# A change to a kernel

A Trainium2 kernel in raw Bass. Each change is traced through the code before it is run; then its result is given, and at the end why.

## The inputs

From the reference program:

~~~python
D_MODEL = 1024
BATCH = 1
SEQ = 1024
DEPTH = 1
DEC_BATCH = 1
DEC_SEQ = 256
PAST_LEN = 128
CHUNK = 128
A_WIDTH = 1024
A_GROUPS = 8
A_GROUP_DIM = A_WIDTH // A_GROUPS
N_HEADS = 8
QK_NOPE_DIM = 128
QK_ROPE_DIM = 64
QK_HEAD_DIM = QK_NOPE_DIM + QK_ROPE_DIM
V_HEAD_DIM = 128
Q_LORA_RANK = 256
KV_LORA_RANK = 128
ROPE_THETA = 10000.0
Q_BLOCK = 128
N_EXPERTS = 16
EXPERT_FF = 1024
CAPACITY_FACTOR = 2
NORM_EPS = 1e-6
OFF_UV = 0
OFF_CQ = OFF_UV + 2 * A_WIDTH
OFF_CKV = OFF_CQ + Q_LORA_RANK
OFF_KR = OFF_CKV + KV_LORA_RANK
OFF_GA = OFF_KR + QK_ROPE_DIM
OFF_GB = OFF_GA + D_MODEL
IN_COLS = OFF_GB + D_MODEL
kernel_name = "hybrid_gmlp_mla_ec_encoder"
_drawn_inputs = setup_inputs
def setup_inputs(seed: int = 0) -> dict:
    key = jax.random.key(seed)
    ks = jax.random.split(key, 24)
    def nrm(k, shape, fan_in):
        return jax.random.normal(k, shape, jnp.float32) * (fan_in ** -0.5)
    def gain(k, shape):
        return 1.0 + 0.02 * jax.random.normal(k, shape, jnp.float32)
    L = DEPTH
    return {
        "x_prompt": jax.random.normal(ks[0], (BATCH, SEQ, D_MODEL), jnp.float32),
        "x_sample": jax.random.normal(ks[1], (DEC_BATCH, DEC_SEQ, D_MODEL), jnp.float32),
        "norm1_g": gain(ks[2], (L, D_MODEL)),
        "w_in": nrm(ks[3], (L, D_MODEL, IN_COLS), D_MODEL),
        "v_norm_g": gain(ks[4], (L, A_WIDTH)),
        "w_spatial": nrm(ks[5], (L, A_GROUPS, CHUNK, CHUNK), CHUNK),
        "b_spatial": gain(ks[6], (L, A_GROUPS, CHUNK)),
        "w_a_out": nrm(ks[7], (L, A_WIDTH, D_MODEL), A_WIDTH),
        "q_norm_g": gain(ks[8], (L, Q_LORA_RANK)),
        "w_uq": nrm(ks[9], (L, Q_LORA_RANK, N_HEADS * QK_HEAD_DIM), Q_LORA_RANK),
        "kv_norm_g": gain(ks[10], (L, KV_LORA_RANK)),
        "w_ukv": nrm(ks[11], (L, KV_LORA_RANK, N_HEADS * (QK_NOPE_DIM + V_HEAD_DIM)), KV_LORA_RANK),
        "q_head_g": gain(ks[12], (L, QK_HEAD_DIM)),
        "k_head_g": gain(ks[13], (L, QK_HEAD_DIM)),
        "w_b_out": nrm(ks[14], (L, N_HEADS * V_HEAD_DIM, D_MODEL), N_HEADS * V_HEAD_DIM),
        "w_out": nrm(ks[15], (L, D_MODEL, D_MODEL), D_MODEL),
        "norm2_g": gain(ks[16], (L, D_MODEL)),
        "w_router": nrm(ks[17], (L, D_MODEL, N_EXPERTS), D_MODEL),
        "w_gate": nrm(ks[18], (L, N_EXPERTS, D_MODEL, EXPERT_FF), D_MODEL),
        "w_up": nrm(ks[19], (L, N_EXPERTS, D_MODEL, EXPERT_FF), D_MODEL),
        "w_down": nrm(ks[20], (L, N_EXPERTS, EXPERT_FF, D_MODEL), EXPERT_FF),
    }
def setup_inputs(seed=0):
    import zlib
    import numpy as np
    out = dict(_drawn_inputs(seed))
    spreads = {}
    factors = {'norm1_g': 2.998,
     'v_norm_g': 5.293,
     'b_spatial': 5.695,
     'q_norm_g': 8.0,
     'kv_norm_g': 8.0,
     'q_head_g': 8.0,
     'k_head_g': 8.0,
     'norm2_g': 3.229}
    for name, (base, spread) in spreads.items():
        noise = np.random.default_rng([zlib.crc32(name.encode()), seed]).standard_normal(out[name].shape)
        drawn = base * np.exp(spread * noise) if base else spread * noise
        out[name] = __import__('jax').numpy.asarray(drawn.astype(out[name].dtype))
    for name, factor in factors.items():
        out[name] = (out[name] * factor).astype(out[name].dtype)
    return out
~~~

## The kernel

This version passes the check below. Parts that the changes do not touch are left out, as marked.

~~~python
from contextlib import ExitStack
import concourse.bass as bass
from concourse import mybir
F32 = mybir.dt.float32
F32R = mybir.dt.float32r
U32 = mybir.dt.uint32
ALU = mybir.AluOpType
ACT = mybir.ActivationFunctionType
AX_X = mybir.AxisListType.X
P = 128
D = 1024
KD = D // P
TP, TS = 1024, 256
T = TP + TS
NCH = T // P
NCH_P = TP // P
BLOCKS = [(0, 512), (512, 512), (1024, 256)]
BANK = 512
H = 8
# ... lines 20 to 31 left out
G_C, G_V, G_U, G_GATE, G_A, G_B, G_OUT = 0, 4, 12, 20, 36, 44, 52
def build(nc, x_p, x_s, norm1_g, w_in, v_norm_g, w_spatial, b_spatial, w_a_out, q_norm_g, w_uq,
# ... lines 34 to 36 left out
    with ctx:
        def sem(name):
            return ctx.enter_context(nc.semaphore(name))
        def sb(stack, name, shape, dt=F32):
            return stack.enter_context(nc.sbuf_tensor(name, shape, dt))
        def f32(ap):
            return ap.bitcast(F32)
        v_d = nc.dram_tensor("v_d", [KD, P, T], F32).ap()
        u_d = nc.dram_tensor("u_d", [KD, P, T], F32).ap()
# ... lines 46 to 52 stand in the diff
        def bank(b, n=BANK, w=1):
            return PS[:, b * BANK:b * BANK + n * w]
        def lin_set(j, b):
            o = 3 * BANK * j + BLOCKS[b][0]
            return PS[:, o:o + BLOCKS[b][1]]
# ... lines 58 to 97 left out
        w_hi = sb(ctx, "w_hi", [P, 2, KD, P], F32R)
        w_lo = sb(ctx, "w_lo", [P, 2, KD, P], F32R)
        stg = sb(ctx, "stg", [P, 2, T])
        gt = sb(ctx, "gt", [P, 2, T])
        region_a = 2 * KD * T * 4
        with ExitStack() as s:
            act_hi = sb(s, "act_hi", [P, KD, T], F32R)
            act_lo = sb(s, "act_lo", [P, KD, T], F32R)
            with ExitStack() as s2:
                x_in = sb(s2, "x_in", [P, NCH, D])
                xn = sb(s2, "xn", [P, 2, D])
                htmp = sb(s2, "htmp", [P, 2, KD, P])
            with ExitStack() as s2:
                tab_q = sb(s2, "tab_q", [P, T])
                cq_hi = sb(s2, "cq_hi", [P, 2, T], F32R)
                cq_lo = sb(s2, "cq_lo", [P, 2, T], F32R)
                ckv = sb(s2, "ckv", [P, T])
                krf = sb(s2, "krf", [P, T])
                sq_kr = sb(s2, "sq_kr", [P, T])
                ckv_hi = sb(s2, "ckv_hi", [P, T], F32R)
                ckv_lo = sb(s2, "ckv_lo", [P, T], F32R)
# ... lines 119 to 130 left out
                with ExitStack() as s3:
# ... lines 132 to 135 left out
                    ak_hi = sb(s3, "ak_hi", [P, P], F32R)
                    ak_lo = sb(s3, "ak_lo", [P, P], F32R)
                    kf = sb(s3, "kf", [P, T])
                    diag = sb(s3, "diag", [P, T])
# ... lines 140 to 146 stand in the diff
                with ExitStack() as s3:
                    xs_p = sb(s3, "xs_p", [P, D])
                    xs_s = sb(s3, "xs_s", [CAP_S, D])
                    xT_hi = sb(s3, "xT_hi", [P, KD, P], F32R)
# ... lines 151 to 163 left out
                x2_end = sb(s2, "x2_room", [P, NCH, D])
                g2b = sb(s2, "g2b", [P, D])
                wr = sb(s2, "wr", [P, KD, E])
                lg = sb(s2, "lg", [P, NCH, E])
                aff = sb(s2, "aff", [P, NCH, E])
                affT = sb(s2, "affT", [E, T])
                topv = sb(s2, "topv", [E, 2, P])
                topi = sb(s2, "topi", [E, 2, P], U32)
                topf = sb(s2, "topf", [E, 2, P])
                gates = sb(s2, "gates", [P, 2, E])
                rows = sb(s2, "rows", [P, 3, E], U32)
# ... lines 175 to 190 left out
        h2, h2T = w_raw[:, :, :, :], gt[:, :, 0:D]
        tab_k, sq_v = gt[:, 0, :], gt[:, 1, :]
        ut = gt[:, 0, :]
        sq_q, sq_qr, sq_k = stg[:, 0, :], gt[:, 0, :], gt[:, 1, :]
        rt1, rt2 = stg[0:ROPE, 1, :], prob[:, :, :].rearrange("p a n -> p (a n)")[0:ROPE, 0:T]
        rt3 = diag[0:ROPE, :]
        names = """consts params n1_ssq n1_small n1_xn n1_tr n1_h n1_hi n1_lo
# ... lines 198 to 204 stand in the diff
            r_in rt_pe0 r_ssq r_small r_h r_t r_hT r_exp r_dve y_out h_out0 h_out1 a_t a_T tk rt_pe rows_s
            e_in0 e_in1 e_in2 e_in3 e_hi e_lo e_pe g_ap g_as u_ap u_as d_ap d_as
           ix_g ix_s gath tx_pe txs_pe xh_act xl_dve xs_dve silu_p silu_s mul_p mul_s th_pe ths_pe hh_act
            hl_dve hs_dve ob_act ob_dve scat passed_pool passed_pe""".split()
# ... lines 209 to 215 stand in the diff
        w_in_s = [S["w_in0"], S["w_in1"]]
        stored = [S["stored0"], S["stored1"]]
# ... lines 218 to 224 stand in the diff
            return pe.matmul(out, ll, rh, start=False, stop=last)
        w_in_v = w_in.rearrange("(k p) n -> p k n", p=P)
        x_view = [x_p.rearrange("(c p) d -> p c d", p=P), x_s.rearrange("(c p) d -> p c d", p=P)]
        def w_tile(kind, m):
# ... lines 229 to 248 left out
        def run_frames(eng, frame):
            frame(0)
            frame(1)
            with eng.Fori(2, E - 1) as e:
# ... lines 253 to 255 left out
        PE_STEPS, ACT_STEPS, DVE_STEPS = 17, 11, 17
        block = ctx.enter_context(nc.Block())
        @block.sync
        def _(sp):
# ... lines 260 to 272 stand in the diff
                sp.dma_start(x_in[:, 2 * n:2 * n + 2], src).then_inc(x_in_s[n], 16)
            sp.dma_start(w_raw[:, 0], w_in_v[:, :, OFF_CQ:OFF_CQ + P]).then_inc(w_in_s[0], 16)
            sp.dma_start(w_raw[:, 1], w_in_v[:, :, OFF_CQ + P:OFF_CQ + 2 * P]).then_inc(w_in_s[1], 16)
            for dst, src in ((g1c, norm1_g.rearrange("(k p) -> p k", p=P)),
# ... lines 277 to 283 left out
                sp.dma_start(dst, src, allow_slow_non_contiguous=True).then_inc(S["params"], 16)
            sp.wait_ge(S["w_lo_s"], 1)
            sp.dma_start(w_raw[:, 0], w_in_v[:, :, OFF_CQ + 2 * P:OFF_CQ + 3 * P]).then_inc(w_in_s[0], 16)
            sp.wait_ge(S["w_lo_s"], 2)
# ... lines 288 to 292 left out
            for kind, g0 in (("v", G_V), ("u", G_U)):
                with sp.Fori(0, KD // 2) as i:
                    for j in range(2):
                        load_w(g0 + 2 * i + j, j, w_tile(kind, 2 * i + j))
            for j in range(2):
                sp.wait_ge(stored[j], 16 * KD)
            sp.wait_ge(S["c_dve"], 21)
            with sp.Fori(0, KD) as i:
# ... lines 301 to 305 left out
                sp.wait_ge(S["sp_y"], at("sp_y", 3 * i))
                sp.dma_start(ut, u_d[i]).then_inc(S["sp_uin"], 16)
                sp.dma_start(bb[:], b_spatial[bass.ds(i, 1), :].to_broadcast([P, P])).then_inc(S["sp_bin"], 16)
                sp.dma_start(vg, v_norm_g.rearrange("(k p o) -> k p o", p=P, o=1)[i]).then_inc(S["sp_bin"], 16)
# ... lines 310 to 318 stand in the diff
                    load_w(G_A + 2 * i + j, j, w_tile("a", 2 * i + j))
                    sp.wait_ge(S["evac"], 3 * (G_A - 1) + 3 * (2 * i + j))
                    sp.dma_start(gt[:, j, :], g_d[2 * i + j]).then_inc(gt_in[j], 16)
            uq = w_uq.rearrange("(k p) n -> p k n", p=P)
            sp.wait_ge(S["evac"], 3 * G_A)
            with sp.Fori(0, H) as h:
                sp.wait_ge(S["ap_pe"], at("ap_pe", PE_STEPS * h))
                sp.dma_start(aq_raw[:, :, 0:HEAD], uq[:, :, bass.ds(h * HEAD, HEAD)]).then_inc(S["aw_in"], 16)
                sp.dma_start(aq_raw[:, :, 192:224], uq[:, :, bass.ds(h * HEAD + (NOPE + 32), 32)]).then_inc(S["aw_in"], 16)
                sp.dma_start(aq_raw[:, :, 224:256], uq[:, :, bass.ds(h * HEAD + NOPE, 32)]).then_inc(S["aw_in"], 16)
# ... lines 329 to 358 stand in the diff
            sp.dma_start(y_p.rearrange("(c p) d -> p c d", p=P), x2[:, 0:NCH_P]).then_inc(S["y_out"], 16)
            sp.dma_start(y_s.rearrange("(c p) d -> p c d", p=P), x2[:, NCH_P:NCH]).then_inc(S["y_out"], 16)
            sp.wait_ge(S["blk"], 3 * (G_OUT + KD))
            mats = {"g": w_gate, "u": w_up, "d": w_down}
# ... lines 363 to 373 left out
        def _(pool):
# ... lines 375 to 384 left out
            with pool.Fori(0, NCH // 2) as i:
                for j in range(2):
                    pool.wait_ge(S["n1_hi"], 2 * i + (j + 1))
                    pool.tensor_tensor(act_lo[:, :, bass.ds((2 * i + j) * P, P)], htmp[:, j],
                                       f32(act_hi[:, :, bass.ds((2 * i + j) * P, P)]),
                                       ALU.subtract).then_inc(S["n1_lo"], 1)
            def split(g, j, loads):
                pool.wait_ge(w_in_s[j], 16 * loads)
                pool.wait_ge(S["blk"], 3 * (g - 1)) if not isinstance(g, int) or g > 1 else None
                settled()
                pool.tensor_scalar(w_hi[:, j], w_raw[:, j], 1.0, 0.0, ALU.mult, ALU.add).then_inc(S["w_hi_s"], 1)
                pool.wait_ge(S["w_hi_s"], g + 1)
                pool.tensor_tensor(w_lo[:, j], w_raw[:, j], f32(w_hi[:, j]), ALU.subtract).then_inc(S["w_lo_s"], 1)
            for g in range(4):
                split(g, g % 2, [1, 1, 2, 4][g])
            def split_loop(g0):
                with pool.Fori(0, KD // 2) as i:
                    for j in range(2):
                        split(g0 + 2 * i + j, j, i + (g0 // 2 + 1 + 2 * j))
            split_loop(G_V)
            split_loop(G_U)
            with pool.Fori(0, KD) as i:
                split(G_GATE + 2 * i, 0, i + (G_GATE // 2 + 1))
                split(G_GATE + 2 * i + 1, 1, i + (G_GATE // 2 + 3))
            split_loop(G_A)
            with pool.Fori(0, H) as h:
                pool.wait_ge(S["aw_in"], 64 * h + 64)
                settled()
                pool.tensor_scalar(aq_hi[:], aq_raw[:], 1.0, 0.0, ALU.mult, ALU.add).then_inc(S["aw_hi"], 1)
                pool.tensor_scalar(ak_hi[:], akv_raw[:, 0:P], 1.0, 0.0, ALU.mult, ALU.add).then_inc(S["aw_hi"], 1)
                pool.wait_ge(S["aw_hi"], at("aw_hi", 2 * h + 2))
                pool.tensor_tensor(aq_lo[:], aq_raw[:], f32(aq_hi[:]), ALU.subtract).then_inc(S["aw_lo"], 1)
                pool.tensor_tensor(ak_lo[:], akv_raw[:, 0:P], f32(ak_hi[:]), ALU.subtract).then_inc(S["aw_lo"], 1)
            split_loop(G_B)
            split_loop(G_OUT)
# ... lines 420 to 431 left out
            def scatter(e):
# ... lines 433 to 439 left out
                pool.indirect_dma_start(y_p, bass.IndirectOffsetOnAxis(ap=ixs_p[:, 0:1], axis=0), ob_p[:], None,
                                        compute_op=ALU.add).then_inc(S["scat"], 16)
                pool.indirect_dma_start(y_s, bass.IndirectOffsetOnAxis(ap=ixs_s[:, 0:1], axis=0), ob_s[:], None,
                                        compute_op=ALU.add).then_inc(S["scat"], 16)
# ... lines 444 to 458 left out
        def _(pe):
            pe.wait_ge(S["consts"], 4)
            with pe.Fori(0, NCH // 2) as i:
# ... lines 462 to 466 left out
            def lin(g, j, between=None):
                pe.wait_ge(S["w_lo_s"], g + 1)
                if not isinstance(g, int) or g > 1:
                    pe.wait_ge(S["evac"], 3 * (g - 1))
                for b, (t0, tn) in enumerate(BLOCKS):
                    for k in range(KD):
                        last = mm3(pe, lin_set(j, b), w_hi[:, j, k], w_lo[:, j, k],
                                   act_hi[:, k, t0:t0 + tn], act_lo[:, k, t0:t0 + tn], k == 0, k == KD - 1)
                    last.then_inc(S["blk"], 1)
                    if between:
                        between(b)
            def lin_loop(g0, between=None):
                with pe.Fori(0, KD // 2) as i:
                    for j in range(2):
                        lin(g0 + 2 * i + j, j, (lambda b: between(i, j, b)) if between else None)
            pe.wait_ge(S["n1_lo"], NCH)
            for g in range(4):
                lin(g, g % 2)
            lin_loop(G_V)
            for n, (src, need, sem_) in enumerate(((rs_v, 4, "c_dve"), (krf, 5, "c_dve"), (acc_v, KD, "v_acc"))):
                pe.wait_ge(S[sem_], need)
                for b, (t0, tn) in enumerate(BLOCKS):
# ... lines 489 to 491 left out
                    pe.matmul(bank(6 + q % 2, tn), ones[:], src[:, t0:t0 + tn], start=True,
                              stop=True).then_inc(S["c_sta"], 1)
            lin_loop(G_U)
            pe.wait_ge(S["c_stev"], 9)
            with pe.Fori(0, KD) as i:
                def gating(j, b):
                    t0, tn = BLOCKS[b]
# ... lines 499 to 513 left out
                    else:
# ... lines 515 to 517 left out
                            pe.wait_ge(S["sp_act"], at("sp_act", 3 * i + (b - 1)))
                        o = bank(7 - b % 2)
                        for c in range(tn // P):
                            last = pe.matmul(o[:, c * P:(c + 1) * P], vtok[:, t0 + c * P:t0 + (c + 1) * P],
                                             wsT[:], start=True, stop=True)
# ... lines 523 to 530 stand in the diff
                def dve(n):
                    pe.wait_ge(S["ap_dve"], at("ap_dve", DVE_STEPS * h + n))
                def acts(n):
                    pe.wait_ge(S["ap_act"], at("ap_act", ACT_STEPS * h + n))
                def column_sums(out, parts):
                    for c in range(NCH):
                        for n, src in enumerate(parts):
                            last = pe.matmul(out[:, c:c + 1], src[:, c * P:(c + 1) * P], ones[0:src.shape[0], 0:1],
                                             start=(n == 0), stop=(n == len(parts) - 1))
                    last.then_inc(S["ap_pe"], 1)
                def project_q(half, j):
                    for b, (t0, tn) in enumerate(BLOCKS):
                        for k in range(2):
                            w = slice(half * P, half * P + P)
                            last = mm3(pe, lin_set(j, b), aq_hi[:, k, w], aq_lo[:, k, w],
                                       cq_hi[:, k, t0:t0 + tn], cq_lo[:, k, t0:t0 + tn], k == 0, k == 1)
                        last.then_inc(S["ap_pe"], 1)
                pe.wait_ge(S["aw_lo"], at("aw_lo", 2 * h + 2))
                pe.wait_ge(S["tl_dve"], at("tl_dve", NCH * h))
                for b, (t0, tn) in enumerate(BLOCKS):
                    mm3(pe, lin_set(1, b), ak_hi[:], ak_lo[:], ckv_hi[:, t0:t0 + tn],
                        ckv_lo[:, t0:t0 + tn], True, True).then_inc(S["ap_pe"], 1)
# ... lines 553 to 559 left out
                for b, (t0, tn) in enumerate(BLOCKS):
                    pe.matmul(lin_set(0, b), ones[:], diag[:, t0:t0 + tn], start=True,
                              stop=True).then_inc(S["ap_pe"], 1)
                dve(7)
                for b, (t0, tn) in enumerate(BLOCKS):
# ... lines 565 to 567 left out
                    last.then_inc(S["ap_pe"], 1)
# ... lines 569 to 573 left out
                def scores(c):
                    k0, kn = keys(c)
# ... lines 576 to 579 left out
                    for o in range(0, kn, BANK):
                        n = min(BANK, kn - o)
                        k = slice(k0 + o, k0 + o + n)
# ... lines 583 to 597 left out
                def values(b):
                    t0, tn = BLOCKS[b]
                    k0, kn = keys(t0 // P)
                    pe.wait_ge(S["tl_dve"], at("tl_dve", NCH * h + (t0 + tn) // P))
                    pe.wait_ge(S["ov_act"], at("ov_act", 3 * h + max(b - 1, 0)))
                    for k in range(kn // P):
                        v = slice(k0 + k * P, k0 + (k + 1) * P)
                        last = mm3(pe, bank(6 + b % 2, tn), v_hi[:, v], v_lo[:, v], pt_hi[:, k, 0:tn],
                                   pt_lo[:, k, 0:tn], k == 0, k == kn // P - 1)
                    last.then_inc(S["pv_pe"], 1)
                for c in range(NCH + 2):
                    if c < NCH:
                        scores(c)
                    if c in (6, 10):
                        values(c // 4 - 1)
# ... lines 613 to 621 stand in the diff
                    pe.wait_ge(S["evac"], 3 * (2 * i + (G_OUT + j)) + (d + 1))
                    s = 3 * (2 * i + j) + d
                    pe.wait_ge(S["x2_dve"], at("x2_dve", s - 1))
                    for c in range(tn // P):
# ... lines 626 to 632 stand in the diff
                pe.wait_ge(S["r_hT"], n + 1)
                for k in range(KD):
                    last = pe.matmul(bank(6)[:, n * E:(n + 1) * E], h2T[:, n % 2, k * P:(k + 1) * P], wr[:, k],
                                     start=(k == 0), stop=(k == KD - 1))
# ... lines 637 to 653 left out
            for n, src in enumerate((topv[:, 0], topv[:, 1], topf[:, 0], topf[:, 1])):
                pe.transpose(bank(3)[:, n * E:(n + 1) * E], src, ident[0:E, 0:E]).then_inc(S["rt_pe"], 1)
# ... lines 656 to 683 left out
            def frame(e):
                is0, is1, is_last = (isinstance(e, int) and e == v for v in (0, 1, E))
                for n, (kind, ee, kk, q, slot) in enumerate(pieces(e)):
# ... lines 687 to 733 left out
        def _(act):
# ... lines 735 to 742 left out
            with act.Fori(0, NCH // 2) as i:
                for j in range(2):
                    act.wait_ge(S["n1_h"], 2 * i + (j + 1))
                    act.activation(act_hi[:, :, bass.ds((2 * i + j) * P, P)], htmp[:, j], ACT.Copy).then_inc(S["n1_hi"], 1)
            dst = [ct[:, 0, :], ct[:, 1, :], ckv[:], ct[:, 2, :]]
            act.wait_ge(S["n1_lo"], NCH)
            for g in range(4):
                for b, (t0, tn) in enumerate(BLOCKS):
                    act.wait_ge(S["blk"], 3 * g + b + 1)
                    act.activation(dst[g][:, t0:t0 + tn], lin_set(g % 2, b), ACT.Copy).then_inc(S["evac"], 1)
            def evac(g, j, func, out, uses, guard=None):
                for b, (t0, tn) in enumerate(BLOCKS):
                    act.wait_ge(S["blk"], 3 * g + (b + 1))
                    if b == 0:
                        if uses is not None:
                            act.wait_ge(stored[j], 16 * uses)
                        if guard is not None:
                            guard()
                    act.activation(stg[:, j, t0:t0 + tn], lin_set(j, b), func).then_inc(S["evac"], 1)
                act.wait_ge(S["evac"], 3 * g + 3)
                act.dma_start(out, stg[:, j, :]).then_inc(stored[j], 16)
            for j in range(2):
                evac(G_V + j, j, ACT.Gelu, v_d[j], None)
            with act.Fori(1, KD // 2) as i:
                for j in range(2):
                    evac(2 * i + (G_V + j), j, ACT.Gelu, v_d[2 * i + j], i,
                         lambda: act.wait_ge(S["v_acc"], 2 * i + (j - 1)))
            rs = [rs_v, krf, rs_v]
            for n in range(3):
                for b, (t0, tn) in enumerate(BLOCKS):
# ... lines 773 to 779 left out
            for m in range(2):
                act.wait_ge(S["c_dve"], 9 + m)
                act.activation(cq_hi[:, m], ct[:, m, :], ACT.Copy, scale=gqn[:, m:m + 1]).then_inc(S["c_act"], 1)
            act.wait_ge(S["c_dve"], 13)
            act.activation(ckv_hi[:], ckv[:], ACT.Copy).then_inc(S["c_act"], 1)
            with act.Fori(0, KD // 2) as i:
                for j in range(2):
                    evac(2 * i + (G_U + j), j, ACT.Gelu, u_d[2 * i + j], i + 4)
            with act.Fori(0, KD) as i:
                def gated(j):
                    g = 2 * i + (G_GATE + j)
                    for b, (t0, tn) in enumerate(BLOCKS):
                        act.wait_ge(S["blk"], 3 * g + (b + 1))
                        if b == 0:
                            act.wait_ge(stored[j], 16 * i + 16 * KD)
                        act.activation(stg[:, j, t0:t0 + tn], lin_set(j, b), ACT.Sigmoid).then_inc(S["evac"], 1)
                        if j == 0:
# ... lines 797 to 799 left out
                            act.activation(vtok[:, t0:t0 + tn], bank(6 + b % 2, tn), ACT.Copy).then_inc(S["sp_tok"], 1)
                            if b == 2:
                                act.activation(wsT[:], bank(6)[:, 2 * P:3 * P], ACT.Copy).then_inc(S["sp_tok"], 1)
                    act.wait_ge(S["evac"], 3 * g + 3)
                    act.dma_start(g_d[2 * i + j], stg[:, j, :]).then_inc(stored[j], 16)
                gated(0)
# ... lines 806 to 818 stand in the diff
                    act.dma_start(za_d[2 * i + j], stg[:, j, :]).then_inc(stored[j], 16)
            for j in range(2):
                act.wait_ge(stored[j], 16 * 20)
            with act.Fori(0, H) as h:
                a0, d0, p0 = ACT_STEPS * h, DVE_STEPS * h, PE_STEPS * h
                def own(n):
                    act.wait_ge(S["ap_act"], at("ap_act", a0 + n))
                def dve(n):
                    act.wait_ge(S["ap_dve"], at("ap_dve", d0 + n))
                def products(n):
                    act.wait_ge(S["ap_pe"], at("ap_pe", p0 + n))
                def done(i_):
                    i_.then_inc(S["ap_act"], 1)
# ... lines 832 to 835 left out
                done(act.activation(q_hi[:], lin_all(0), ACT.Copy, scale=gq))
# ... lines 837 to 841 left out
                done(act.activation(k_hi[:], kf[:], ACT.Copy))
                dve(9)
                done(act.activation(kr2[0:ROPE], rt3, ACT.Copy))
                done(act.activation(kr2[ROPE:P], rt3, ACT.Copy))
                dve(10)
                done(act.activation(qr2[0:ROPE], rt1, ACT.Copy))
# ... lines 848 to 850 left out
                done(act.activation(v_hi[:], lin_all(1), ACT.Copy))
# ... lines 852 to 859 left out
                def high(c):
# ... lines 861 to 865 left out
                    act.activation(pt_hi[:, 0:n, o:o + P], bank(4, n * P), ACT.Copy).then_inc(S["th_act"], 1)
                def out(b):
                    t0, tn = BLOCKS[b]
# ... lines 869 to 872 left out
                    act.activation(ostg[:, slot, 0:tn], bank(6 + slot, tn), ACT.Copy).then_inc(S["ov_act"], 1)
                    act.wait_ge(S["ov_act"], at("ov_act", 3 * h + (b + 1)))
                    act.dma_start(o_d[h][:, t0:t0 + tn], ostg[:, slot, 0:tn]).then_inc(st, 16)
                for c in range(NCH + 2):
                    if c > 1:
                        high(c - 2)
                    if c < NCH:
                        expo(c)
                    if c in (7, 11):
# ... lines 882 to 896 stand in the diff
                        act.wait_ge(S["blk"], 3 * (2 * i + (G_OUT + j)) + (b + 1))
                        if b == 0:
                            act.wait_ge(S["ld_lo"], at("ld_lo", 3 * KD))
                            act.wait_ge(S["ot_pe"], at("ot_pe", 6 * i))
                        act.activation(stg[:, j, t0:t0 + tn], lin_set(j, b), ACT.Copy).then_inc(S["evac"], 1)
            act.wait_ge(S["x2_dve"], at("x2_dve", 3 * KD))
            for n in range(NCH):
                if n > 1:
                    act.wait_ge(S["r_ssq"], n - 1)
                act.activation(stg[:, n % 2, 0:D], x2[:, n, :], ACT.Square, accum_out=ssq2[:, n:n + 1]).then_inc(S["r_ssq"], 1)
            act.wait_ge(S["r_small"], 1)
            act.activation(std2, var2, ACT.Sqrt).then_inc(S["r_small"], 1)
            for n in range(NCH):
# ... lines 910 to 915 left out
                act.activation(h2T[:, n % 2], bank(2 * (n % 2), D), ACT.Copy).then_inc(S["r_hT"], 1)
# ... lines 917 to 919 left out
            act.activation(affT[:], PS[0:E, 0:T], ACT.Copy).then_inc(S["a_T"], 1)
            def frame(e):
                is0, is1, is_last = (isinstance(e, int) and e == v for v in (0, 1, E))
                more = not (isinstance(e, int) and e >= E - 1)
                for n, (kind, ee, kk, q, slot) in enumerate(pieces(e)):
# ... lines 925 to 932 left out
                    act.activation(ehi[:, pt], raw[:, slot], ACT.Copy).then_inc(S["e_hi"], 1)
# ... lines 934 to 947 left out
            def rows_hi(e):
                act.wait_ge(S["tx_pe"], e + 1)
                act.activation(xT_hi[:], bank(0, D), ACT.Copy).then_inc(S["xh_act"], 1)
            def hidden(e):
                act.wait_ge(S["th_pe"], e + 1)
                act.activation(hT_hi[:], bank(2, D), ACT.Copy).then_inc(S["hh_act"], 1)
            def out(e):
# ... lines 955 to 957 left out
                act.activation(ob_p[:], bank(4, D), ACT.Copy, scale=gates[:, 0, bass.ds(e, 1)]).then_inc(S["ob_act"], 1)
# ... lines 959 to 962 left out
        def _(dve):
            dve.wait_ge(S["n1_ssq"], NCH)
            dve.tensor_scalar(var1, ssq1, 1.0 / D, EPS, ALU.mult, ALU.add).then_inc(S["n1_small"], 1)
# ... lines 966 to 986 left out
            with dve.Fori(1, NCH // 2 - 1) as i:
# ... lines 988 to 996 left out
            dve.wait_ge(S["evac"], 3 * 2)
            step(dve.tensor_tensor(rs_v[:], ct[:, 0, :], ct[:, 0, :], ALU.mult), 2)
            step(dve.tensor_tensor(acc_v[:], ct[:, 1, :], ct[:, 1, :], ALU.mult), 3)
            step(dve.tensor_tensor(rs_v[:], rs_v[:], acc_v[:], ALU.add), 4)
            dve.wait_ge(S["evac"], 3 * 3)
            step(dve.tensor_tensor(krf[:], ckv[:], ckv[:], ALU.mult), 5)
            dve.wait_ge(S["evac"], 3 * 4)
            step(dve.tensor_tensor(sq_kr[0:ROPE], ct[0:ROPE, 2, :], ct[0:ROPE, 2, :], ALU.mult), 6)
            step(dve.memset(acc_v[:], 0.0), 7)
            with dve.Fori(0, KD // 2) as i:
                for j in range(2):
                    dve.wait_ge(S["evac"], 6 * i + (3 * (G_V + j) + 3))
                    dve.tensor_tensor(sq_v, stg[:, j, :], stg[:, j, :], ALU.mult).then_inc(S["v_sq"], 1)
                    dve.wait_ge(S["v_sq"], 2 * i + (j + 1))
                    dve.tensor_tensor(acc_v[:], acc_v[:], sq_v, ALU.add).then_inc(S["v_acc"], 1)
# ... lines 1012 to 1022 left out
            step(dve.tensor_tensor(krf[0:ROPE], krf[0:ROPE], ct[0:ROPE, 2, :], ALU.add), 16)
            for m in range(2):
                dve.wait_ge(S["c_act"], m + 1)
                step(dve.scalar_tensor_tensor(out=cq_lo[:, m], in0=ct[:, m, :], scalar=gqn[:, m:m + 1],
                                              in1=f32(cq_hi[:, m]), op0=ALU.mult, op1=ALU.subtract), 17 + m)
            dve.wait_ge(S["c_act"], 3)
            step(dve.tensor_tensor(ckv_lo[:], ckv[:], f32(ckv_hi[:]), ALU.subtract), 19)
# ... lines 1030 to 1033 left out
            with dve.Fori(0, KD) as i:
# ... lines 1035 to 1039 left out
                for b, (t0, tn) in enumerate(BLOCKS):
                    dve.wait_ge(S["sp_m"], at("sp_m", 3 * i + (b + 1)))
                    dve.scalar_tensor_tensor(
                        out=yt[:, t0:t0 + tn].rearrange("p (c q) -> p c q", q=P),
                        in0=bank(7 - b % 2, tn).rearrange("p (c q) -> p c q", q=P), scalar=vg,
                        in1=bb[:].unsqueeze(1).to_broadcast([P, tn // P, P]), op0=ALU.mult,
                        op1=ALU.add).then_inc(S["sp_act"], 1)
# ... lines 1047 to 1060 stand in the diff
                    dve.wait_ge(stored[j], uses)
                for b, (t0, tn) in enumerate(BLOCKS):
                    dve.wait_ge(S["blk"], 3 * g + (b + 1))
                    dve.tensor_tensor(stg[:, j, t0:t0 + tn], lin_set(j, b), gt[:, j, t0:t0 + tn],
                                      ALU.mult).then_inc(S["evac"], 1)
            with dve.Fori(0, KD // 2) as i:
                for j in range(2):
                    gate_a(i, j, 2 * i + (G_A + j), 16 * i + 16 * 2 * KD)
            dve.wait_ge(S["blk"], 3 * G_B)
            dve.memset(f32(krl[ROPE:P]), 0.0).then_inc(S["c_dve"], 1)
            with dve.Fori(0, H) as h:
                a0, d0, p0 = ACT_STEPS * h, DVE_STEPS * h, PE_STEPS * h
                def own(n):
                    dve.wait_ge(S["ap_dve"], at("ap_dve", d0 + n))
                def acts(n):
                    dve.wait_ge(S["ap_act"], at("ap_act", a0 + n))
                def products(n):
                    dve.wait_ge(S["ap_pe"], at("ap_pe", p0 + n))
                def done(i_):
                    i_.then_inc(S["ap_dve"], 1)
# ... lines 1081 to 1083 left out
                done(dve.tensor_scalar(rk_v, bank(6, NCH), 1.0 / HEAD, EPS, ALU.mult, ALU.add))
                acts(3)
                done(dve.scalar_tensor_tensor(out=q_lo[:], in0=lin_all(0), scalar=gq, in1=f32(q_hi[:]),
                                              op0=ALU.mult, op1=ALU.subtract))
# ... lines 1088 to 1100 left out
                done(dve.tensor_tensor(rt1, rt1, rt2, ALU.add))
                acts(6)
                done(dve.tensor_tensor(k_lo[:], kf[:], f32(k_hi[:]), ALU.subtract))
                acts(7)
                done(dve.tensor_tensor(krl[0:ROPE], rt3, f32(kr2[0:ROPE]), ALU.subtract))
                acts(9)
                done(dve.tensor_tensor(qr2[ROPE:P], rt1, f32(qr2[0:ROPE]), ALU.subtract))
                products(17)
                done(dve.tensor_scalar(rq_v, bank(7, NCH), 1.0 / HEAD, EPS, ALU.mult, ALU.add))
# ... lines 1110 to 1114 left out
                done(dve.tensor_tensor(v_lo[:], lin_all(1), f32(v_hi[:]), ALU.subtract))
# ... lines 1116 to 1132 left out
                def low(c):
# ... lines 1134 to 1136 left out
                    dve.tensor_tensor(pt_lo[:, 0:n, o:o + P], bank(4, n * P).rearrange("p (k q) -> p k q", q=P),
                                      f32(pt_hi[:, 0:n, o:o + P]), ALU.subtract).then_inc(S["tl_dve"], 1)
                for c in range(NCH + 2):
                    if c < NCH:
                        top(c)
                    if c > 1:
# ... lines 1143 to 1162 stand in the diff
                    m = 2 * i + j
                    for b, (t0, tn) in enumerate(BLOCKS):
                        dve.wait_ge(S["ot_pe"], at("ot_pe", 3 * m + (b + 1)))
                        x = x2[:, t0 // P:(t0 + tn) // P, bass.ds(m * P, P)]
                        dve.tensor_tensor(x, bank(6 + (3 * j + b) % 2, tn).rearrange("p (c q) -> p c q", q=P), x,
                                          ALU.add).then_inc(S["x2_dve"], 1)
            dve.wait_ge(S["r_ssq"], NCH)
            dve.wait_ge(S["r_in"], 32)
            dve.tensor_scalar(var2, ssq2, 1.0 / D, EPS, ALU.mult, ALU.add).then_inc(S["r_small"], 1)
# ... lines 1172 to 1187 left out
            rstep(dve.tensor_tensor(lg[:], logit, lmx.unsqueeze(2).to_broadcast([P, NCH, E]), ALU.subtract), 2)
            dve.wait_ge(S["r_exp"], 1)
            rstep(dve.tensor_reduce(lsum, aff[:], AX_X, ALU.add), 3)
# ... lines 1191 to 1198 left out
            for grp, (t0, tn, cap) in enumerate(((0, TP, CAP_P), (TP, TS, CAP_S))):
# ... lines 1200 to 1214 left out
            dve.tensor_scalar(rows[:, 2], bank(3)[:, 3 * E:4 * E], float(TP), None, ALU.add).then_inc(S["rows_s"], 1)
            dve.wait_ge(S["rows_s"], 5)
            dve.wait_ge(S["y_out"], 32)
            def frame(e):
                is0, is1, is_last = (isinstance(e, int) and e == v for v in (0, 1, E))
                more = not (isinstance(e, int) and e >= E - 1)
                for n, (kind, ee, kk, q, slot) in enumerate(pieces(e)):
# ... lines 1222 to 1227 left out
                    dve.tensor_tensor(elo[:, pt], raw[:, slot], f32(ehi[:, pt]), ALU.subtract).then_inc(S["e_lo"], 1)
# ... lines 1229 to 1244 left out
            def rows_lo(e):
                dve.wait_ge(S["xh_act"], e + 1)
                dve.tensor_tensor(xT_lo[:], bank(0, D).rearrange("p (k t) -> p k t", k=KD), f32(xT_hi[:]),
                                  ALU.subtract).then_inc(S["xl_dve"], 1)
                dve.wait_ge(S["txs_pe"], e + 1)
                dve.tensor_copy(xT_s[:], bank(7, GN).rearrange("p (k t) -> p k t", k=KD)).then_inc(S["xs_dve"], 1)
            def hidden(e):
                dve.wait_ge(S["hh_act"], e + 1)
                dve.tensor_tensor(hT_lo[:], bank(2, D).rearrange("p (k t) -> p k t", k=KD), f32(hT_hi[:]),
                                  ALU.subtract).then_inc(S["hl_dve"], 1)
# ... lines 1255 to 1278 left out
def kernel(**inputs):
# ... lines 1280 to 1289 left out
    for name, a in arrays.items():
        args.append(nc.dram_tensor(name, a.shape, mybir.dt.from_np(a.dtype), kind="ExternalInput").ap())
    args.append(nc.dram_tensor("y_p", (TP, D), F32, kind="ExternalOutput").ap())
    args.append(nc.dram_tensor("y_s", (TS, D), F32, kind="ExternalOutput").ap())
# ... lines 1294 to 1296 left out
~~~

## The check

Each version is built for the chip and then run in the instruction-level simulator with its race detector on. The run must end, and the outputs must be finite and agree with the reference within bounds. A version can fail by a data race, a semaphore race, a deadlock, NaN or inf, wrong values, a read of memory that it has not written, or a refusal by the build. The simulator fills memory that was never written with NaN and refuses most reads of bytes that still belong to an earlier tile.

## Change 1, to the kernel above

~~~diff
--- before.py
+++ after.py
@@ -46,7 +46,6 @@
         g_d = nc.dram_tensor("g_d", [2 * KD, P, T], F32).ap()
         y_d = nc.dram_tensor("ya_d", [KD, P, T], F32).ap()
         za_d = nc.dram_tensor("za_d", [KD, P, T], F32).ap()
-        z_d = nc.dram_tensor("z_d", [KD, P, T], F32).ap()
         o_d = nc.dram_tensor("o_d", [H, P, T], F32).ap()
         h_d = nc.dram_tensor("h_d", [T, D], F32).ap()
         PS = ctx.enter_context(nc.psum_tensor("PS", [P, 8 * BANK], F32))
@@ -140,7 +139,8 @@
                     prob = sb(s3, "prob", [P, 2, TP])
                     ostg = sb(s3, "ostg", [P, 2, BANK])
             with ExitStack() as s2:
-                zt = sb(s2, "zt", [P, 2, T])
+                o_all = sb(s2, "o_all", [P, KD, T])
+                z_all = sb(s2, "z_all", [P, KD, T])
             with ExitStack() as s2:
                 with ExitStack() as s3:
                     x2 = sb(s3, "x2", [P, NCH, D])
@@ -198,7 +198,7 @@
             w_in0 w_in1 w_hi_s w_lo_s blk evac stored0 stored1 v_sq v_acc
             c_dve c_act c_sta c_stev
             sp_vin sp_wsin sp_uin sp_bin sp_vn sp_t sp_tok sp_m sp_act sp_y sp_stored
-            ld_in0 ld_in1 ld_hi ld_lo gt_in0 gt_in1 zt_in0 zt_in1 z_mul
+            ld_in0 ld_in1 ld_hi ld_lo gt_in0 gt_in1 o_back za_in z_sum
             aw_in aw_hi aw_lo ap_pe ap_act ap_dve
             qk_pe mx_dve nm_dve ex_act rc_dve pr_dve t_pe th_act tl_dve pv_pe ov_act o_st0 o_st1
             x2_in ot_pe x2_dve
@@ -209,7 +209,7 @@
         S = {n: sem(n) for n in names}
         credit = {n: 2 for n in """sp_t sp_y sp_m sp_act sp_tok sp_vn aw_lo aw_hi ap_pe ap_act ap_dve
             qk_pe mx_dve nm_dve ex_act rc_dve pr_dve t_pe th_act tl_dve pv_pe ov_act ld_lo
-            z_mul ot_pe x2_dve""".split()}
+            z_sum ot_pe x2_dve""".split()}
         credit.update(o_st0=32, o_st1=32, sp_stored=32)
         def at(name, n):
             return n + credit.get(name, 0)
@@ -218,7 +218,6 @@
         x_in_s = [sem(f"x_loaded{n}") for n in range(5)]
         ld_in = [S["ld_in0"], S["ld_in1"]]
         gt_in = [S["gt_in0"], S["gt_in1"]]
-        zt_in = [S["zt_in0"], S["zt_in1"]]
         def mm3(pe, out, lh, ll, rh, rl, first, last):
             pe.matmul(out, lh, rh, start=first, stop=False)
             pe.matmul(out, lh, rl, start=False, stop=False)
@@ -260,13 +259,6 @@
             def load_w(g, j, view):
                 sp.wait_ge(S["w_lo_s"], g - 1)
                 sp.dma_start(w_raw[:, j], view).then_inc(w_in_s[j], 16)
-            def load_act(src, n0):
-                for j in range(2):
-                    sp.dma_start(stg[:, j, :], src[j]).then_inc(ld_in[j], 16)
-                with sp.Fori(1, KD // 2) as i:
-                    for j in range(2):
-                        sp.wait_ge(S["ld_lo"], at("ld_lo", n0 + 2 * i + (j - 1)))
-                        sp.dma_start(stg[:, j, :], src[2 * i + j]).then_inc(ld_in[j], 16)
             col = lambda a: a.rearrange("(p o) -> p o", o=1)
             for n in range(5):
                 src = x_view[0][:, 2 * n:2 * n + 2] if n < 4 else x_view[1][:, 0:2]
@@ -310,9 +302,14 @@
             sp.wait_ge(S["sp_stored"], at("sp_stored", 16 * KD))
             for j in range(2):
                 sp.wait_ge(stored[j], 16 * 2 * KD)
-            load_act(y_d, 0)
             for j in range(2):
+                sp.dma_start(stg[:, j, :], y_d[j]).then_inc(ld_in[j], 16)
                 load_w(G_A + j, j, w_tile("a", j))
+            with sp.Fori(1, KD // 2) as i:
+                for j in range(2):
+                    sp.wait_ge(S["ld_lo"], at("ld_lo", 2 * i + (j - 1)))
+                    sp.dma_start(stg[:, j, :], y_d[2 * i + j]).then_inc(ld_in[j], 16)
+            for j in range(2):
                 sp.dma_start(gt[:, j, :], g_d[j]).then_inc(gt_in[j], 16)
             with sp.Fori(1, KD // 2) as i:
                 for j in range(2):
@@ -329,30 +326,34 @@
                 sp.dma_start(akv_raw[:], w_ukv[:, bass.ds(h * 256, 256)]).then_inc(S["aw_in"], 16)
             for j in range(2):
                 load_w(G_B + j, j, w_tile("b", j))
+            sp.wait_ge(S["ap_pe"], at("ap_pe", PE_STEPS * H))
+            sp.wait_ge(S["ap_dve"], at("ap_dve", DVE_STEPS * H))
+            sp.wait_ge(S["ap_act"], at("ap_act", ACT_STEPS * H))
+            sp.wait_ge(S["o_st0"], at("o_st0", 32 * (H - 1)))
+            sp.wait_ge(S["o_st1"], at("o_st1", 16 * (H - 1)))
+            sp.dma_start(o_all[:, 0:H - 1], o_d[0:H - 1].rearrange("h p t -> p h t")).then_inc(S["o_back"], 16)
+            for j in range(2):
+                sp.dma_start(gt[:, j, :], g_d[KD + j]).then_inc(gt_in[j], 16)
             sp.wait_ge(S["o_st0"], at("o_st0", 32 * H))
             sp.wait_ge(S["o_st1"], at("o_st1", 16 * H))
+            sp.dma_start(o_all[:, H - 1], o_d[H - 1]).then_inc(S["o_back"], 16)
             for j in range(2):
                 sp.wait_ge(stored[j], 16 * 20)
             sp.wait_ge(S["tl_dve"], at("tl_dve", NCH * H))
-            load_act(o_d, KD)
-            for j in range(2):
-                sp.dma_start(gt[:, j, :], g_d[KD + j]).then_inc(gt_in[j], 16)
-                sp.dma_start(zt[:, j, :], za_d[j]).then_inc(zt_in[j], 16)
+            for k0, k1 in ((0, 2), (2, KD)):
+                sp.dma_start(z_all[:, k0:k1], za_d[k0:k1].rearrange("k p t -> p k t")).then_inc(S["za_in"], 16)
             with sp.Fori(1, KD // 2) as i:
                 for j in range(2):
                     load_w(G_B + 2 * i + j, j, w_tile("b", 2 * i + j))
-                    sp.wait_ge(S["z_mul"], at("z_mul", 2 * i + (j - 1)))
+                    sp.wait_ge(S["z_sum"], at("z_sum", 2 * i + (j - 1)))
                     sp.dma_start(gt[:, j, :], g_d[2 * i + (KD + j)]).then_inc(gt_in[j], 16)
-                    sp.wait_ge(stored[j], 16 * 20 + 16 * i)
-                    sp.dma_start(zt[:, j, :], za_d[2 * i + j]).then_inc(zt_in[j], 16)
-            for j in range(2):
-                sp.wait_ge(stored[j], 16 * 24)
+            sp.wait_ge(S["ld_lo"], at("ld_lo", 2 * KD))
             sp.dma_start(x2[:, 0:NCH_P], x_view[0]).then_inc(S["x2_in"], 16)
             sp.dma_start(x2[:, NCH_P:NCH], x_view[1]).then_inc(S["x2_in"], 16)
-            load_act(z_d, 2 * KD)
             with sp.Fori(0, KD // 2) as i:
                 for j in range(2):
                     load_w(G_OUT + 2 * i + j, j, w_tile("o", 2 * i + j))
+            sp.wait_ge(S["ld_lo"], at("ld_lo", 3 * KD))
             sp.dma_start(g2b[:], norm2_g.rearrange("(o d) -> o d", o=1).to_broadcast([P, D])).then_inc(S["r_in"], 16)
             sp.dma_start(wr[:], w_router.rearrange("(k p) e -> p k e", p=P)).then_inc(S["r_in"], 16)
             sp.wait_ge(S["x2_dve"], at("x2_dve", 3 * KD))
@@ -523,8 +524,24 @@
                         last.then_inc(S["sp_m"], 1)
                 lin(G_GATE + 2 * i, 0, lambda b: gating(0, b))
                 lin(G_GATE + 2 * i + 1, 1, lambda b: gating(1, b))
-            pe.wait_ge(S["ld_lo"], at("ld_lo", KD))
-            lin_loop(G_A)
+            def lin_split(g0, n0, between=None):
+                for j in range(2):
+                    pe.wait_ge(S["w_lo_s"], g0 + j + 1)
+                    pe.wait_ge(S["evac"], 3 * (g0 + j - 1))
+                for k in range(KD):
+                    pe.wait_ge(S["ld_lo"], at("ld_lo", n0 + k + 1))
+                    for j in range(2):
+                        for b, (t0, tn) in enumerate(BLOCKS):
+                            last = mm3(pe, lin_set(j, b), w_hi[:, j, k], w_lo[:, j, k],
+                                       act_hi[:, k, t0:t0 + tn], act_lo[:, k, t0:t0 + tn], k == 0, k == KD - 1)
+                            if k == KD - 1:
+                                last.then_inc(S["blk"], 1)
+                                if between:
+                                    between(0, j, b)
+                with pe.Fori(1, KD // 2) as i:
+                    for j in range(2):
+                        lin(g0 + 2 * i + j, j, (lambda b: between(i, j, b)) if between else None)
+            lin_split(G_A, 0)
             pe.wait_ge(S["evac"], 3 * G_B)
             pe.wait_ge(S["c_dve"], 22)
             with pe.Fori(0, H) as h:
@@ -613,9 +630,7 @@
                     if c > 1:
                         turn(c - 2)
                 values(2)
-            pe.wait_ge(S["ld_lo"], at("ld_lo", 2 * KD))
-            lin_loop(G_B)
-            pe.wait_ge(S["ld_lo"], at("ld_lo", 3 * KD))
+            lin_split(G_B, KD)
             def back(i, j, b):
                 for d in {0: [], 1: [0], 2: [1, 2]}[b]:
                     t0, tn = BLOCKS[d]
@@ -626,7 +641,7 @@
                         last = pe.transpose(bank(6 + (3 * j + d) % 2)[:, c * P:(c + 1) * P],
                                             stg[:, j, t0 + c * P:t0 + (c + 1) * P], ident[:])
                     last.then_inc(S["ot_pe"], 1)
-            lin_loop(G_OUT, back)
+            lin_split(G_OUT, 2 * KD, back)
             pe.wait_ge(S["x2_dve"], at("x2_dve", 3 * KD))
             pe.wait_ge(S["r_in"], 32)
             def logits(n):
@@ -806,13 +821,11 @@
                 gated(1)
                 act.wait_ge(S["sp_y"], at("sp_y", 3 * i + 3))
                 act.dma_start(y_d[i], yt[:]).then_inc(S["sp_stored"], 16)
-            def split_hi(n0):
-                with act.Fori(0, KD // 2) as i:
-                    for j in range(2):
-                        act.wait_ge(ld_in[j], 16 * i + (16 + 8 * n0))
-                        act.activation(act_hi[:, 2 * i + j, :], stg[:, j, :], ACT.Copy).then_inc(S["ld_hi"], 1)
             act.wait_ge(S["blk"], 3 * G_A)
-            split_hi(0)
+            with act.Fori(0, KD // 2) as i:
+                for j in range(2):
+                    act.wait_ge(ld_in[j], 16 * i + 16)
+                    act.activation(act_hi[:, 2 * i + j, :], stg[:, j, :], ACT.Copy).then_inc(S["ld_hi"], 1)
             with act.Fori(0, KD // 2) as i:
                 for j in range(2):
                     act.wait_ge(S["evac"], 6 * i + (3 * G_A + 3 * j + 3))
@@ -882,15 +895,15 @@
                         out(c // 4 - 1)
                 out(2)
             act.wait_ge(S["pv_pe"], at("pv_pe", 3 * H))
-            split_hi(KD)
-            for j in range(2):
-                act.wait_ge(S["z_mul"], at("z_mul", j + 1))
-                act.dma_start(z_d[j], zt[:, j, :]).then_inc(stored[j], 16)
-            with act.Fori(1, KD // 2) as i:
-                for j in range(2):
-                    act.wait_ge(S["z_mul"], at("z_mul", 2 * i + (j + 1)))
-                    act.dma_start(z_d[2 * i + j], zt[:, j, :]).then_inc(stored[j], 16)
-            split_hi(2 * KD)
+            act.wait_ge(S["o_back"], 16)
+            with act.Fori(0, H - 1) as h:
+                act.activation(act_hi[:, h, :], o_all[:, h, :], ACT.Copy).then_inc(S["ld_hi"], 1)
+            act.wait_ge(S["o_back"], 32)
+            act.activation(act_hi[:, H - 1, :], o_all[:, H - 1, :], ACT.Copy).then_inc(S["ld_hi"], 1)
+            act.wait_ge(S["blk"], 3 * G_OUT)
+            with act.Fori(0, KD) as k:
+                act.wait_ge(S["z_sum"], at("z_sum", k + 1))
+                act.activation(act_hi[:, k, :], z_all[:, k, :], ACT.Copy).then_inc(S["ld_hi"], 1)
             with act.Fori(0, KD // 2) as i:
                 for j in range(2):
                     for b, (t0, tn) in enumerate(BLOCKS):
@@ -1047,14 +1060,17 @@
                     dve.wait_ge(S["sp_act"], at("sp_act", 3 * i + (b + 1)))
                     dve.tensor_tensor(yt[:, t0:t0 + tn], yt[:, t0:t0 + tn], ut[:, t0:t0 + tn],
                                       ALU.mult).then_inc(S["sp_y"], 1)
-            def split_lo(n0):
-                with dve.Fori(0, KD // 2) as i:
-                    for j in range(2):
-                        dve.wait_ge(S["ld_hi"], 2 * i + (n0 + j + 1))
-                        dve.tensor_tensor(act_lo[:, 2 * i + j, :], stg[:, j, :], f32(act_hi[:, 2 * i + j, :]),
-                                          ALU.subtract).then_inc(S["ld_lo"], 1)
-            split_lo(0)
+            with dve.Fori(0, KD // 2) as i:
+                for j in range(2):
+                    dve.wait_ge(S["ld_hi"], 2 * i + (j + 1))
+                    dve.tensor_tensor(act_lo[:, 2 * i + j, :], stg[:, j, :], f32(act_hi[:, 2 * i + j, :]),
+                                      ALU.subtract).then_inc(S["ld_lo"], 1)
             dve.wait_ge(S["ld_lo"], at("ld_lo", KD))
+            def split_lo(n0, src):
+                with dve.Fori(0, KD) as k:
+                    dve.wait_ge(S["ld_hi"], k + (n0 + 1))
+                    dve.tensor_tensor(act_lo[:, k, :], src[:, k, :], f32(act_hi[:, k, :]),
+                                      ALU.subtract).then_inc(S["ld_lo"], 1)
             def gate_a(i, j, g, uses):
                 dve.wait_ge(gt_in[j], 16 * i + 16)
                 if uses is not None:
@@ -1143,20 +1159,24 @@
                         low(c - 2)
                     if c < NCH:
                         norm(c)
-            split_lo(KD)
+            split_lo(KD, o_all)
             def gate_b(i, j, g):
                 dve.wait_ge(gt_in[j], 16 * i + (16 * KD // 2 + 16))
-                dve.wait_ge(zt_in[j], 16 * i + 16)
                 for b, (t0, tn) in enumerate(BLOCKS):
                     dve.wait_ge(S["blk"], 3 * g + (b + 1))
                     dve.tensor_tensor(gt[:, j, t0:t0 + tn], lin_set(j, b), gt[:, j, t0:t0 + tn],
                                       ALU.mult).then_inc(S["evac"], 1)
                 dve.wait_ge(S["evac"], 3 * g + 3)
-                dve.tensor_tensor(zt[:, j, :], zt[:, j, :], gt[:, j, :], ALU.add).then_inc(S["z_mul"], 1)
-            with dve.Fori(0, KD // 2) as i:
+                z = z_all[:, 2 * i + j, :]
+                dve.tensor_tensor(z, z, gt[:, j, :], ALU.add).then_inc(S["z_sum"], 1)
+            dve.wait_ge(S["za_in"], 16)
+            for j in range(2):
+                gate_b(0, j, G_B + j)
+            dve.wait_ge(S["za_in"], 32)
+            with dve.Fori(1, KD // 2) as i:
                 for j in range(2):
                     gate_b(i, j, 2 * i + (G_B + j))
-            split_lo(2 * KD)
+            split_lo(2 * KD, z_all)
             dve.wait_ge(S["x2_in"], 32)
             with dve.Fori(0, KD // 2) as i:
                 for j in range(2):
~~~

### Trace

1. Hunks in order.
- `z_d` is dropped.
- `zt` becomes `o_all` and `z_all`, each [P, 8, 1280] F32.
- Semaphores `zt_in0/1` and `z_mul` become `o_back`, `za_in` and `z_sum` (credit 2).
- The `zt_in` list goes.
- SP: `load_act` goes and the y loads are inlined.
- SP: the attention tail gets ap/o_st waits, two `o_all` loads on `o_back`, early `gt` loads, and two `z_all` loads on `za_in`. `x2` is gated by `ld_lo`, and `g2b` by `ld_lo` 3*KD.
- PE: `lin_split` runs the first two groups of A, B and OUT k-outermost over banks 0-5.
- ACT: high parts come from `stg`, `o_all`, `z_all`.
- DVE: low parts come from the same sources, and `gate_b` sums in place in `z_all`.

2. Space. `o_all` + `z_all` = 2*8*1280*4 = 81,920 bytes. Printed neighbours in the same scope: `tab_q` 5,120, `cq_hi`/`cq_lo` 20,480, and `ckv`, `krf`, `sq_kr` 15,360 make 40,960. Then come `ckv_hi`/`ckv_lo` 10,240, ak 1,024, `kf` 5,120, `diag` 5,120, `prob` 8,192 and `ostg` 4,096. That is 74,752 before the left-out lines 132-135. If these hold `aq_raw/hi/lo` [P,2,256] (6,144) and `akv_raw` (1,024), the old peak is already 81,920. Known outer tensors are act 81,920, `w_hi`/`w_lo` 16,384, `stg`/`gt` 20,480 and `w_raw` 8,192. With the new pair this is 208,896 against about 212,800. The small constants are left out, so the total cannot be finished; no overflow is shown.

3. Does the `o_all` load overwrite live attention data? By declaration order it covers `tab_q` to `sq_kr`, all projection operands. SP waits `ap_pe` at 17*8, `ap_dve` at 17*8 and `ap_act` at 11*8, each plus credit, which covers every counted projection step of head 7. Closed by those three waits. The early `gt` loads replace `sq_qr` and `sq_k`, also projection scratch, and the same waits cover them.

4. Are `o_d[0:7]` written by then? Each head puts two stores on `o_st0` (b = 0, 2) and one on `o_st1`. SP waits 32*7 and 16*7 plus credit. A slot's next store should follow the previous store's completion because `ostg[:, slot]` is reused. That guard stands in left-out lines 869 to 872, so no fault is claimed. `o_d[7]` follows the waits for 32*8 and 16*8.

5. `o_back`. SP issues `sp.dma_start(o_all[:, 0:H - 1], ...).then_inc(S["o_back"], 16)`, then two `gt` loads, waits for `o_st0` and `o_st1` of head 7, and issues `sp.dma_start(o_all[:, H - 1], o_d[H - 1]).then_inc(S["o_back"], 16)`. ACT does `act.wait_ge(S["o_back"], 16)` and then reads `o_all[:, h, :]` for h = 0..6. Does anything make the first load complete before the second starts? The waits between them name `o_st0` and `o_st1`, which count ACT's stores. None names `o_back` or any consumer of the first load. ACT's first `ld_hi` for this phase comes after the wait itself, and SP does not wait on it. So both loads can be in flight together.

6. What does 16 then mean? The Trainium skill's DMA page says that up to 16 engines add 1 each, that completion is not FIFO per issuing engine, and that two DMAs in flight on one semaphore can let a wait pass before the earlier one has landed. Example: 12 engines of the 7-head load have posted, and 4 engines of the one-head load post, so `o_back` = 16 while four engines' shares of heads 0..6 are missing. The first load is 7*5,120*128 = 4,587,520 bytes and the second 655,360. Elapsed attention work may usually separate them, but elapsed time is not an order. The wait for 16 can be met by different increments. This one stays open as a fault.

7. `za_in`. The loop `for k0, k1 in ((0, 2), (2, KD))` issues two loads back to back, both `.then_inc(S["za_in"], 16)`, with no wait at all between them. DVE does `dve.wait_ge(S["za_in"], 16)` and then `gate_b(0, j, ...)` reads and writes `z_all[:, 0]` and `z_all[:, 1]`. The six-slice load's early engines can fill the count. Same fault, with the overlap much closer. The later `wait_ge(S["za_in"], 32)` needs all increments and is sound.

8. Are printed waits elsewhere of that kind? `x_in_s[n]` gives each of five loads its own semaphore. `x2_in` and `r_in` are waited at 32, the full sum of two. `gt_in[j]` is reloaded only after `z_sum` shows the slot consumed: for i = 1, j = 0 SP waits for z_sum 1 plus credit, for i = 3, j = 1 for 6 plus credit. `ld_in[j]` reloads wait for `ld_lo`. The partial waits on `o_back` and `za_in` are new.

9. `z_all` over `ckv_hi`..`ostg`: `ap_pe` covers the ckv pair, `tl_dve` at 80 plus credit comes after every use of `prob` through transposes, and both o_st waits cover `ostg`. The `stored` waits at 320 cover `za_d`. Closed.

10. `lin_split`. For G_B, PE waits for `w_lo_s` 45 and 46, `evac` 129 and 132, then for k = 0 `ld_lo` KD+1, for k = 3 KD+4, for k = 7 KD+8, plus credit. Six accumulation groups are open at once, one per bank 0..5, so no start flag clears another group. `blk` rises only at k = 7, in order j 0 then 1, b 0..2, which matches 3*g+b+1. In OUT, `back(0, j, b)` waits on `evac`. ACT's evacuation needs `ld_lo` 3*KD, and PE is past that at k = 7. No cycle.

11. Overwrites of `act_hi`: phase B follows `pv_pe` 3*H; phase OUT follows `blk` 3*G_OUT = 156, when all B products are done. DVE's `act_lo` writes follow `ld_hi`, which follows those. `z_sum` k+1 precedes ACT's read of slice k. Closed.

12. `x2` (40,960 bytes) matches `o_all` exactly if both start the scope. Its load waits for `ld_lo` 2*KD, after both reads of `o_all`. `g2b` waits for `ld_lo` 3*KD, after the reads of `z_all`. Closed.

13. Weighing. Allocation, accumulation and reuse of buffers hold on the printed lines. The faults are the two intermediate waits on semaphores shared by DMAs that may be in flight together: `o_back` at 16 is met first, then `za_in` at 16. A data race on `o_all` or `z_all` follows from either, but its root is the ambiguous count. The forecast is that the race detector reports a semaphore race.

Verdict before the run: it fails with a semaphore race (chance of passing: 10 in 100).

### Result

The version failed with a semaphore race.

~~~text
SemaphoreRace: SP (I-324) increments semaphore 140:o_back from 16 to 32 and is not ordered after Activation (I-5466)'s wait for it >= 16, which can be met by SP (I-319) (incremented it to 16) and also by this update: on hardware the wait may pass after either.
~~~

## Trying a fix

Steps 5 and 6 found this fault: I-319 and I-324 are SP's two `o_all` loads, and I-5466 is Activation's wait for `o_back` at 16. Step 7's `za_in` has the same slip. Each load needs its own semaphore, which leaves the loads free to overlap.

~~~diff
--- before.py
+++ after.py
@@ -199,5 +199,5 @@
             c_dve c_act c_sta c_stev
             sp_vin sp_wsin sp_uin sp_bin sp_vn sp_t sp_tok sp_m sp_act sp_y sp_stored
-            ld_in0 ld_in1 ld_hi ld_lo gt_in0 gt_in1 o_back za_in z_sum
+            ld_in0 ld_in1 ld_hi ld_lo gt_in0 gt_in1 o_back0 o_back1 za_in0 za_in1 z_sum
             aw_in aw_hi aw_lo ap_pe ap_act ap_dve
             qk_pe mx_dve nm_dve ex_act rc_dve pr_dve t_pe th_act tl_dve pv_pe ov_act o_st0 o_st1
@@ -332,15 +332,15 @@
             sp.wait_ge(S["o_st0"], at("o_st0", 32 * (H - 1)))
             sp.wait_ge(S["o_st1"], at("o_st1", 16 * (H - 1)))
-            sp.dma_start(o_all[:, 0:H - 1], o_d[0:H - 1].rearrange("h p t -> p h t")).then_inc(S["o_back"], 16)
+            sp.dma_start(o_all[:, 0:H - 1], o_d[0:H - 1].rearrange("h p t -> p h t")).then_inc(S["o_back0"], 16)
             for j in range(2):
                 sp.dma_start(gt[:, j, :], g_d[KD + j]).then_inc(gt_in[j], 16)
             sp.wait_ge(S["o_st0"], at("o_st0", 32 * H))
             sp.wait_ge(S["o_st1"], at("o_st1", 16 * H))
-            sp.dma_start(o_all[:, H - 1], o_d[H - 1]).then_inc(S["o_back"], 16)
+            sp.dma_start(o_all[:, H - 1], o_d[H - 1]).then_inc(S["o_back1"], 16)
             for j in range(2):
                 sp.wait_ge(stored[j], 16 * 20)
             sp.wait_ge(S["tl_dve"], at("tl_dve", NCH * H))
-            for k0, k1 in ((0, 2), (2, KD)):
-                sp.dma_start(z_all[:, k0:k1], za_d[k0:k1].rearrange("k p t -> p k t")).then_inc(S["za_in"], 16)
+            for k0, k1, za_s in ((0, 2, "za_in0"), (2, KD, "za_in1")):
+                sp.dma_start(z_all[:, k0:k1], za_d[k0:k1].rearrange("k p t -> p k t")).then_inc(S[za_s], 16)
             with sp.Fori(1, KD // 2) as i:
                 for j in range(2):
@@ -896,8 +896,8 @@
                 out(2)
             act.wait_ge(S["pv_pe"], at("pv_pe", 3 * H))
-            act.wait_ge(S["o_back"], 16)
+            act.wait_ge(S["o_back0"], 16)
             with act.Fori(0, H - 1) as h:
                 act.activation(act_hi[:, h, :], o_all[:, h, :], ACT.Copy).then_inc(S["ld_hi"], 1)
-            act.wait_ge(S["o_back"], 32)
+            act.wait_ge(S["o_back1"], 16)
             act.activation(act_hi[:, H - 1, :], o_all[:, H - 1, :], ACT.Copy).then_inc(S["ld_hi"], 1)
             act.wait_ge(S["blk"], 3 * G_OUT)
@@ -1170,8 +1170,8 @@
                 z = z_all[:, 2 * i + j, :]
                 dve.tensor_tensor(z, z, gt[:, j, :], ALU.add).then_inc(S["z_sum"], 1)
-            dve.wait_ge(S["za_in"], 16)
+            dve.wait_ge(S["za_in0"], 16)
             for j in range(2):
                 gate_b(0, j, G_B + j)
-            dve.wait_ge(S["za_in"], 32)
+            dve.wait_ge(S["za_in1"], 16)
             with dve.Fori(1, KD // 2) as i:
                 for j in range(2):
~~~

Each of the four semaphores receives 16 from one load, so a wait for 16 can be met by that load alone. Two more semaphores are taken. `o_back` is number 140 and 81 printed names and `x_loaded` entries follow it, so 256 likely suffices. The remaining risk is a fault the first one hid: an attention buffer's left-out last reader under `o_all`, or the left-out guard behind the `o_st0` and `o_st1` waits. Both look covered. Chance of passing: 83 in 100.

The patched version passed the check.

The pass confirms the cause for `o_back`; `za_in`'s slip was mended in the same patch, so no run tests it alone. The patched version was not run on a chip. The patch cures the fault and gives up two more semaphores, but no overlap. "Each load needs its own semaphore" is too strong: SP could wait for the first load's 16 before issuing the second. The forecast's "Both look covered" is a guess at left-out lines.

## Why change 1 failed

An increment beyond a wait's count is safe when it is ordered after the wait or after the increments that the wait counted; here it is ordered after neither. The Trainium skill's DMA page gives the hardware reason: up to 16 engines each add 1.

Before the change `load_act` used one `ld_in[j]` per slot and within a phase reloaded the slot after `ld_lo`, and `zt_in[j]` was reloaded after a `stored[j]` wait.

By that page a chip could be harmed too: ACT may copy stale parts of `o_all` into `act_hi`. Not run on a chip.

The trace in hindsight. The forecast was right. Steps 5 and 6 decided it.

Step 8 is false where it says "`gt_in[j]` is reloaded only after `z_sum`". The loads of `g_d[KD + j]` come after the `ap_pe`, `ap_dve`, `ap_act` and `o_st` waits, and the loop for `G_A` reloads after an `evac` wait. The verdict did not rest on it.

Steps 2 and 4, step 3 for the last readers of the buffers under `o_all`, and step 9 for its layout rested on left-out lines. The build and the pass of the patched version settle the space doubt, and its clean run leaves no reported fault in the reuse of buffers.

To carry over. When a change splits one load into several DMAs on one semaphore and waits for a count below their sum, check that each later DMA is issued only after that wait has passed or after the increments it counts have arrived; otherwise add such a wait or give each load its own semaphore.
